# A change to a kernel

A Trainium2 kernel in raw Bass. Each change is traced through the code before it is run; then its result is given, and at the end why.

## The inputs

From the reference program:

~~~python
D_MODEL = 1024
BATCH = 1
SEQ = 1024
DEPTH = 2
DEC_BATCH = 8
DEC_SEQ = 8
PAST_LEN = 1024
PAGE_SIZE = 128
N_A_LAYERS = DEPTH // 2
N_B_LAYERS = DEPTH - N_A_LAYERS
N_HEADS = 16
HEAD_DIM = D_MODEL // N_HEADS
CONV_WIDTH = 3
D_FF = -(-8 * D_MODEL // (3 * 256)) * 256
PLE_DIM = 256
Q_BLOCK = 128
EPS = 1e-6
FORGET_BIAS_INIT = 3.0
kernel_name = "yoco_shortconv_forgetting_attn_step"
_drawn_inputs = setup_inputs
def setup_inputs(seed: int = 0) -> dict:
    key = jax.random.key(seed)
    ks = jax.random.split(key, 28)
    n_pages = PAST_LEN // PAGE_SIZE
    n_used = DEC_BATCH * n_pages
    n_pool = n_used + n_used // 4
    def nrm(k, shape, scale):
        return jax.random.normal(k, shape, jnp.float32) * scale
    return {
        'x_prompt': nrm(ks[0], (BATCH, SEQ, D_MODEL), 1.0),
        'x_sample': nrm(ks[1], (DEC_BATCH, DEC_SEQ, D_MODEL), 1.0),
        'state_conv': nrm(ks[2], (N_A_LAYERS, DEC_BATCH, CONV_WIDTH - 1, D_MODEL), 1.0),
        'cache_k': nrm(ks[3], (n_pool, PAGE_SIZE, N_HEADS, HEAD_DIM), 1.0),
        'cache_v': nrm(ks[4], (n_pool, PAGE_SIZE, N_HEADS, HEAD_DIM), 1.0),
        'cache_logf': jax.nn.log_sigmoid(FORGET_BIAS_INIT + nrm(ks[5], (n_pool, PAGE_SIZE, N_HEADS), 1.0)),
        'page_table': jax.random.permutation(ks[6], n_pool)[:n_used].reshape(DEC_BATCH, n_pages).astype(jnp.int32),
        'p_prompt': nrm(ks[7], (DEPTH, BATCH, SEQ, PLE_DIM), 1.0),
        'p_sample': nrm(ks[8], (DEPTH, DEC_BATCH, DEC_SEQ, PLE_DIM), 1.0),
        'norm_g': 1.0 + nrm(ks[9], (DEPTH, 4, D_MODEL), 0.02),
        'w_in': nrm(ks[10], (N_A_LAYERS, D_MODEL, 3 * D_MODEL), D_MODEL ** -0.5),
        'w_conv': nrm(ks[11], (N_A_LAYERS, CONV_WIDTH, D_MODEL), CONV_WIDTH ** -0.5),
        'w_out': nrm(ks[12], (N_A_LAYERS, D_MODEL, D_MODEL), D_MODEL ** -0.5),
        'g_kv': 1.0 + nrm(ks[13], (D_MODEL,), 0.02),
        'w_k': nrm(ks[14], (D_MODEL, D_MODEL), D_MODEL ** -0.5),
        'w_v': nrm(ks[15], (D_MODEL, D_MODEL), D_MODEL ** -0.5),
        'w_f': nrm(ks[16], (D_MODEL, N_HEADS), D_MODEL ** -0.5),
        'b_f': FORGET_BIAS_INIT + nrm(ks[17], (N_HEADS,), 0.1),
        'w_q': nrm(ks[18], (N_B_LAYERS, D_MODEL, D_MODEL), D_MODEL ** -0.5),
        'w_o': nrm(ks[19], (N_B_LAYERS, D_MODEL, D_MODEL), D_MODEL ** -0.5),
        'w_gate': nrm(ks[20], (DEPTH, D_MODEL, D_FF), D_MODEL ** -0.5),
        'w_up': nrm(ks[21], (DEPTH, D_MODEL, D_FF), D_MODEL ** -0.5),
        'w_down': nrm(ks[22], (DEPTH, D_FF, D_MODEL), D_FF ** -0.5),
        'w_ple': nrm(ks[23], (DEPTH, PLE_DIM, D_MODEL), PLE_DIM ** -0.5),
        'w_ple_gate': nrm(ks[24], (DEPTH, D_MODEL, D_MODEL), D_MODEL ** -0.5),
    }
def setup_inputs(seed=0):
    import zlib
    import numpy as np
    out = dict(_drawn_inputs(seed))
    spreads = {}
    factors = {'g_kv': 2.74}
    for name, (base, spread) in spreads.items():
        noise = np.random.default_rng([zlib.crc32(name.encode()), seed]).standard_normal(out[name].shape)
        drawn = base * np.exp(spread * noise) if base else spread * noise
        out[name] = __import__('jax').numpy.asarray(drawn.astype(out[name].dtype))
    for name, factor in factors.items():
        out[name] = (out[name] * factor).astype(out[name].dtype)
    return out
~~~

## The kernel

This version passes the check below. Parts that the changes do not touch are left out, as marked.

~~~python
from contextlib import ExitStack
import concourse.bass as bass
from concourse import mybir
F32 = mybir.dt.float32
F32R = mybir.dt.float32r
I32 = mybir.dt.int32
ALU = mybir.AluOpType
ACT = mybir.ActivationFunctionType
AX_X = mybir.AxisListType.X
ds = bass.ds
P = 128
D = 1024
C = D // P
SEQ = 1024
NB, NQ = 8, 8
NS = NB * NQ
T = SEQ + NS
H, DH = 16, 64
# ... lines 19 to 24 left out
TILES = [(0, 384), (384, 384), (768, T - 768)]
NT = len(TILES)
TOKB = [(128 * i, 128) for i in range(8)] + [(SEQ, NS)]
NTB = len(TOKB)
# ... lines 29 to 31 left out
SLAB0, BLK0 = {}, {}
_s = _b = 0
for _name, _ns, _nb in STAGES:
    SLAB0[_name], BLK0[_name] = _s, _b
    _s, _b = _s + _ns, _b + _nb
SLABS, BLKS = _s, _b
# ... lines 38 to 50 stand in the diff
REG = C * T * 4
B0 = 16640
A_H, A_XH, A_XL, A_Y, A_G = (B0 + i * REG for i in range(5))
# ... lines 54 to 58 left out
def trunk(nc, ins, outs):
# ... lines 60 to 66 left out
    def sb(name, shape, dt, off):
        return nc.alloc_sbuf_tensor_at(name, shape, dt, offset=off)
    h = sb("h", [P, C, T], F32, A_H)
    xs_hi = sb("xs_hi", [P, C, T], F32R, A_XH)
    xs_lo = sb("xs_lo", [P, C, T], F32R, A_XL)
# ... lines 72 to 80 left out
    zconv = sb("zconv", [P, C, T], F32, A_G)
    mix_lo = sb("mix_lo", [P, C, T], F32R, A_G)
    NPAD = SEQ + 2
    cup = sb("cup", [P, NPAD + NB * (NQ + 2)], F32, A_STG)
    cup_s = cup[:, NPAD:].rearrange("p (b t) -> p b t", b=NB)
# ... lines 86 to 93 stand in the diff
    psq = [sb(f"psq{i}", [P, T], F32, A_XL + 4352 * i) for i in range(2)]
    psq_kv = [sb(f"psq_kv{i}", [P, T], F32, A_Y + 4352 * (1 + i)) for i in range(2)]
    psq_att = [sb(f"psq_att{i}", [P, T], F32, A_G + 4352 * i) for i in range(2)]
# ... lines 97 to 110 left out
    def misc(name, shape, dt=F32):
        nonlocal off
        n = 4
        for s in shape[1:]:
            n *= s
        t = sb(name, shape, dt, off)
        off += (n + 31) // 32 * 32
        assert off <= 229344
        return t
    vecT = misc("vecT", [P, C, NVEC])
    ident = misc("ident", [P, P])
    ones = misc("ones", [P, 1])
# ... lines 123 to 129 stand in the diff
    ident_r = sb("ident_r", [P, P], F32R, off + 1024)
    wf_raw = misc("wf_raw", [P, C, H])
    wf_hi = misc("wf_hi", [P, C, H], F32R)
# ... lines 133 to 179 left out
    SSUM = {"n_ffn0": ssum, "n_kv": ssum_kv, "n_ffn1": ssum}
    PSQ = {"n_ffn0": psq, "n_kv": psq_kv, "n_ffn1": psq}
    with ExitStack() as ctx:
        psum = ctx.enter_context(nc.psum_tensor("psum", [P, 8, 512], F32))
        def sem(name):
            return ctx.enter_context(nc.semaphore(name))
        def acc(b, t):
            return psum[:, 3 * (b % 2) + t, 0:TILES[t][1]]
        raw_landed = [sem(f"raw_landed{i}") for i in range(RAWS)]
        hi_ready = sem("hi_ready")
        lo_ready = sem("lo_ready")
        slab_used = sem("slab_used")
        acc_ready = sem("acc_ready")
        acc_free = sem("acc_free")
        consts = sem("consts")
        vec_landed = sem("vec_landed")
        x_landed = [sem(f"x_landed{i}") for i in range(NTB)]
        vec_tr, vec_done = sem("vec_tr"), sem("vec_done")
        tr_ready = sem("tr_ready")
        tr_act, tr_dve = sem("tr_act"), sem("tr_dve")
# ... lines 200 to 206 stand in the diff
        y_normed, h_added = sem("y_normed"), sem("h_added")
        xs_hi_ready, xs_ready = sem("xs_hi_ready"), sem("xs_ready")
# ... lines 209 to 262 left out
        TR_X, TR_K, TR_V = 0, NTB, 2 * NTB
# ... lines 264 to 290 left out
        def ready(blk, t, two=False, second=0):
# ... lines 292 to 294 left out
                return 13, 7, 6
            return b * 21 + 10, b * 11 + 5, b * 10 + 5
# ... lines 297 to 303 stand in the diff
            return y_prompt[0, b0 * P:b1 * P, m * P:(m + 1) * P].rearrange("(b p) d -> p b d", p=P)
        def y_sample_of(m):
# ... lines 306 to 325 left out
        def _(sp):
# ... lines 327 to 350 left out
                def gate_up(g, n, i=None):
                    for u in range(4):
                        src = (wg, wu)[u % 2]
                        load(n + u, cols(src, g * (2 * P) + (u // 2) * P), C, P, i, 12)
                def down(g, n, i=None):
                    rows = wd[ds(g * (2 * P), 2 * P), :].rearrange("(k p) n -> p k n", p=P)
                    for u in range(2):
                        load(n + u, rows[:, :, u * 512:(u + 1) * 512], 2, 512, i, 12)
# ... lines 359 to 590 left out
        def _(act_e):
            A = nc.scalar.activation
            def hi(n, gain=None, i=None, per=0, multiplied=None):
                out, src = w_hi[n % HLS], raw[n % RAWS]
                if i is None:
                    act_e.wait_ge(raw_landed[n % RAWS], n // RAWS * 16 + 16)
                    if multiplied is None:
                        act_e.wait_ge(slab_used, n + 1)
                    else:
                        act_e.wait_ge(acc_ready, multiplied)
                else:
                    act_e.wait_ge(raw_landed[n % RAWS], i * (per // RAWS * 16) + (n // RAWS * 16 + 16))
                    act_e.wait_ge(slab_used, i * per + (n + 1))
                if gain is None:
                    A(out[:, :], src[:, :], ACT.Copy).then_inc(hi_ready, 1)
                else:
                    for c in range(C):
                        ins = A(out[:, c * P:(c + 1) * P], src[:, c * P:(c + 1) * P], ACT.Copy,
                                scale=vecT[:, c, gain:gain + 1])
                    ins.then_inc(hi_ready, 1)
            def hi_run(n, count, gain=None):
                for j in range(n, n + count):
                    hi(j, gain)
            def block_squares(name, src, m, done, count):
                act_e.wait_ge(done, count)
                if m >= 3:
# ... lines 617 to 649 stand in the diff
                    t0, n = TILES[t]
                    act_e.wait_ge(acc_ready, ready(b0 + m, t) if m < 6 else ready(b0 + 6, t, True, m - 6))
                    if m >= 3:
                        act_e.wait_ge(tile_summed, 21 * b + NT * (m - 3) + t + 1)
                    dst = ssum if m == 0 else squares[m % 2]
                    A(dst[:, t0:t0 + n], acc(b0 + m, t), ACT.Square).then_inc(tile_squared, 1)
                    A(y_[:, m, t0:t0 + n], acc(b0 + m, t), ACT.Copy, scale=vecT[:, m, post_row:post_row + 1])\
                        .then_inc(acc_free, 1)
                def high(t, half):
                    t0, n = TILES[t]
                    act_e.wait_ge(h_dve, 6 * b + 2 * t + half + 1)
                    for c in range(4 * half, 4 * half + 4):
                        ins = A(xs_hi[:, c, t0:t0 + n], h[:, c, t0:t0 + n], ACT.Copy,
                                scale=vecT[:, c, pre_row:pre_row + 1])
                    ins.then_inc((xs_half, xs_hi_ready)[half], 1)
                def h_squares(t, half):
# ... lines 666 to 668 left out
                    A(hsq[half][:, :, 0:n], h[:, 4 * half:4 * half + 4, t0:t0 + n], ACT.Square).then_inc(hsq_ready, 1)
# ... lines 670 to 716 left out
            def deviation(q):
                act_e.wait_ge(tok_sum, q + 1)
                c = tok_col(q)
                A(tok_dev[:, c:c + NT], psum[:, 6, c:c + NT], ACT.Sqrt, bias=eps_c[:, :], scale=1.0 / D)\
                    .then_inc(tok_std, 1)
            def keep_row(q):
# ... lines 723 to 734 stand in the diff
                act_e.wait_ge(tr_ready, 2 * g + 1)
                if tr0 == TR_V and tb < 8:
                    A(v_keys[:, tb, 0:512], psum[:, bank, :], ACT.Copy).then_inc(tr_act, 1)
                    return
# ... lines 739 to 758 stand in the diff
                    .then_inc(conv_rows_done, 1)
            act_e.wait_ge(conv_stored, 32)
            joint("out", y_mix, psq, ROW_G + 1, ROW_G + 2, SLAB0["ffn0"])
            def ffn(layer):
                name = f"ffn{layer}"
                n0, b0 = SLAB0[name], BLK0[name]
                def gate_up(n, blk, chunk, par, i=None, first=False):
                    for j in range(2):
# ... lines 767 to 769 left out
                        for t, (t0, nn) in enumerate(TILES):
# ... lines 771 to 774 left out
                            else:
                                act_e.wait_ge(acc_free, blk * NT + (ACCS + 2 * j * NT + t + 1))
                            A(sig[par][:, j, t0:t0 + nn], act[:, t0:t0 + nn], ACT.Sigmoid).then_inc(sig_ready, 1)
# ... lines 778 to 783 left out
                def down(n, i=None):
                    hi(n + 1, None, i, 12)
                    hi(n + 2, None, i, 12)
# ... lines 787 to 841 left out
            def ple(layer, last_row):
# ... lines 843 to 895 left out
                for m in range(C):
# ... lines 897 to 912 left out
                    if layer == 0 and 0 < m < C - 1:
                        block_squares("n_kv", h, m - 1, ple_added, NT * m)
                if layer == 0:
                    split_hi(NT - 1)
# ... lines 917 to 923 stand in the diff
            ins.then_inc(wf_hi_s, 1)
            hi_run(SLAB0["k"] + 3, 5, ROW_KV)
            hi_run(SLAB0["q"], 1, ROW_G + 4)
# ... lines 927 to 929 left out
            A(flog[:, :], flog[:, :], ACT.Exp, scale=-1.0).then_inc(f_act, 1)
            act_e.wait_ge(f_act, 2)
            A(flog[:, :], flog[:, :], ACT.Ln, bias=ones[0:H, :]).then_inc(f_act, 1)
# ... lines 933 to 939 left out
            A(fsum_hi[:, :], fsum[:, :], ACT.Copy).then_inc(f_act, 1)
            hi_run(SLAB0["v"] + 4, 4, ROW_KV)
            act_e.wait_ge(acc_free, ACCS + NT * (BLK0["v"] + 8))
# ... lines 943 to 1040 left out
        def _(dve):
            V = nc.vector
            def copy(out, in_):
                return V.tensor_scalar(out, in_, 1.0, None, ALU.mult)
            def lo(n, gain=None, i=None, per=0):
                part_hi, part = w_hi[n % HLS], raw[n % RAWS]
                out = w_lo[n % RAWS]
                dve.wait_ge(hi_ready, n + 1 if i is None else i * per + (n + 1))
                if gain is None:
                    V.tensor_tensor(out[:, :], part[:, :], part_hi[:, :].bitcast(F32), ALU.subtract).then_inc(lo_ready, 1)
                else:
                    for c in range(C):
                        k = slice(c * P, (c + 1) * P)
                        ins = V.scalar_tensor_tensor(out[:, k], part[:, k], vecT[:, c, gain:gain + 1],
                                                     part_hi[:, k].bitcast(F32), ALU.mult, ALU.subtract)
                    ins.then_inc(lo_ready, 1)
            def lo_run(n, count, gain=None):
                for j in range(n, n + count):
                    lo(j, gain)
            def tile_ready(blk, t, last=False, two=False, second=0):
# ... lines 1061 to 1088 stand in the diff
                if m >= 2:
                    dve.wait_ge(psq_added, summed + m - 1)
                V.tensor_tensor(SSUM[name][:, :], SSUM[name][:, :], PSQ[name][m % 2][:, :], ALU.add)\
                    .then_inc(psq_added, 1)
# ... lines 1093 to 1103 stand in the diff
                dve.wait_ge(tr_ready, 2 * g + 2)
                if tr0 == TR_V and tb < 8:
                    V.tensor_copy(v_keys[:, tb, 512:D], psum[:, bank, :]).then_inc(tr_dve, 1)
                    return
# ... lines 1108 to 1118 stand in the diff
                    m = i * 2 + u
                    mm = ds(m, 1)
                    base = i * (2 * CONV_STEPS) + u * CONV_STEPS + 1
                    done = [0]
                    def step(ins):
                        ins.then_inc(conv_step, 1)
                        done[0] += 1
                    def after(k):
                        dve.wait_ge(conv_step, base + k)
                    def f(t):
# ... lines 1129 to 1141 stand in the diff
                        ins = V.tensor_tensor(cup[:, 2 + t0:2 + t0 + np_], f(zconv[:, mm, t0:t0 + np_]),
                                              acc(3 * u + 2, t)[:, 0:np_], ALU.mult)
                        if np_ < n:
                            step(ins)
                            ins = V.tensor_tensor(cup_s[:, :, 2:], f(zconv[:, mm, SEQ:T]).rearrange("p (b t) -> p b t", b=NB),
                                                  acc(3 * u + 2, t)[:, np_:n].rearrange("p (b t) -> p b t", b=NB), ALU.mult)
# ... lines 1148 to 1154 stand in the diff
                                       cup_s[:, :, NQ:NQ + 2]))
                    zp = f(zconv[:, mm, 0:SEQ])
                    zs = f(zconv[:, mm, SEQ:T]).rearrange("p (b t) -> p b t", b=NB)
                    for k in range(3):
                        wk = vecT[:, mm, ROW_CONV + k:ROW_CONV + k + 1].rearrange("p a b -> p (a b)")
                        if k == 0:
# ... lines 1161 to 1173 stand in the diff
                    dve.wait_ge(z_hi, i * 2 + (u + 1))
                    V.tensor_tensor(f(mix_lo[:, mm, :]), f(zconv[:, mm, :]), f(mix_hi[:, mm, :]).bitcast(F32), ALU.subtract)\
# ... lines 1176 to 1207 left out
            def joint(name, y_, squares, pre_row, xs0):
# ... lines 1209 to 1216 left out
                def scaled(t, half):
# ... lines 1218 to 1220 left out
                    dve.wait_ge(acc_free, ACCS + ready(b0 + 6, t, True, 1))
                    rb = psum[:, 7, 0:n].rearrange("p (o n) -> p o n", o=1).broadcast_to([P, 4, n])
                    V.tensor_tensor(y_[:, k, t0:t0 + n], y_[:, k, t0:t0 + n], rb, ALU.mult).then_inc(y_scaled, 1)
# ... lines 1224 to 1228 left out
                def low(t, chunks=range(C)):
# ... lines 1230 to 1232 left out
                    if chunks[-1] == C - 1:
                        dve.wait_ge(xs_hi_ready, xs0 + t + 1)
                    for c in chunks:
                        ins = V.scalar_tensor_tensor(xs_lo[:, c, t0:t0 + n], h[:, c, t0:t0 + n],
                                                     vecT[:, c, pre_row:pre_row + 1],
                                                     xs_hi[:, c, t0:t0 + n].bitcast(F32), ALU.mult, ALU.subtract)
# ... lines 1239 to 1245 stand in the diff
                            sum_tile(m, t)
                def h_sums(t):
                    n, done = TILES[t][1], 15 * b + 5 * t
                    for half in range(2):
# ... lines 1250 to 1252 left out
                        dve.wait_ge(hsq_summed, done + 2 * half + 1)
# ... lines 1254 to 1257 left out
                        dve.wait_ge(hsq_summed, done + 4)
# ... lines 1259 to 1357 left out
                def down(slab, blk, i=None):
                    for s in range(2):
                        lo(slab + s + 1, None, i, 12)
                        if s == 0:
                            dve.wait_ge(acc_free, blk * NT + ACCS)
                        for m in range(4):
                            for t in range(NT):
                                down_added(blk, 4 * s + m, t)
# ... lines 1366 to 1411 left out
            def ple(layer):
# ... lines 1413 to 1462 left out
                for m in range(C):
                    if m and n0 + m + 1 < SLABS:
                        lo_run(n0 + m + 1, 1, ROW_KV if n0 + m + 1 == SLAB0["k"] else None)
                    for t, (t0, n) in enumerate(TILES):
# ... lines 1467 to 1469 left out
                        dve.wait_ge(acc_free, ACCS + g + 1)
# ... lines 1471 to 1486 left out
            ple(0)
            def kv_scale(t):
# ... lines 1489 to 1498 stand in the diff
                    return
                dve.wait_ge(wf_hi_s, 1)
# ... lines 1501 to 1505 left out
            for t, (t0, n) in enumerate(TILES):
                dve.wait_ge(f_acc, t + 1)
                V.tensor_tensor(fz[:, t0:t0 + n], psum[0:H, 6 + t % 2, 0:n], rbB[0:H, t0:t0 + n], ALU.mult).then_inc(f_z, 1)
# ... lines 1509 to 1676 left out
        def _(pe):
# ... lines 1678 to 1682 left out
            def slab(n, i=None, per=0):
                pe.wait_ge(lo_ready, n + 1 if i is None else i * per + (n + 1))
            def weights(n, k):
                return w_hi[n % HLS][:, k], w_lo[n % RAWS][:, k]
# ... lines 1687 to 1700 left out
            def block8(blk, par, sl, xh, xl, xs0=None, after_tile=None, behind_pair=None):
                for t, (t0, n) in enumerate(TILES):
                    if behind_pair is None:
                        pe.wait_ge(acc_free, blk * NT + (t + 1))
                    else:
                        pe.wait_ge(acc_free, (blk - behind_pair) * NT + (2 * t + behind_pair + 1))
                    if xs0 is not None:
                        tile_in_parts([(acc(par, t), sl)], xh, xl, xs0, t)
                    else:
                        for c in range(C):
                            wh, wl = weights(sl, slice(c * P, (c + 1) * P))
                            ins = three(acc(par, t), wh, wl, xh[:, c, t0:t0 + n], xl[:, c, t0:t0 + n],
                                        c == 0, c == C - 1)
                        ins.then_inc(acc_ready, 1)
                    if after_tile:
                        after_tile(par, t)
            def transposes_in(tr0, src_of):
                for tb, (t0, n) in enumerate(TOKB):
                    g = tr0 + tb
                    if g >= 3:
                        pe.wait_ge(tr_act, g - 2)
                        pe.wait_ge(tr_dve, g - 2)
                    for half in range(2):
# ... lines 1724 to 1766 stand in the diff
                    block8(i * 6 + u, u, u, xs_hi, xs_lo, XS0["in"])
            def plain(name, xh, xl, xs0=None, after=None, start=0, stop=C, after_tile=None):
                for m in range(start, stop):
# ... lines 1770 to 1775 left out
            for t, (t0, n) in enumerate(TILES):
                pe.wait_ge(acc_free, BLK0["out"] * NT + (t + 1))
                for c in range(C - 1):
                    wh, wl = weights(SLAB0["out"], slice(c * P, (c + 1) * P))
# ... lines 1780 to 1782 left out
            for t, (t0, n) in enumerate(TILES):
                wh, wl = weights(SLAB0["out"], slice((C - 1) * P, C * P))
                three(acc(0, t), wh, wl, mix_hi[:, C - 1, t0:t0 + n], mix_lo[:, C - 1, t0:t0 + n],
                      False, True).then_inc(acc_ready, 1)
# ... lines 1787 to 1834 left out
            def first_pair(layer):
# ... lines 1836 to 1850 left out
                for t in range(NT):
# ... lines 1852 to 1866 left out
                    if t < 2:
                        pe.wait_ge(xs_ready, xs0 + t + 1)
# ... lines 1869 to 1876 left out
            def ffn(layer):
                name = f"ffn{layer}"
                n0, b0, c0 = SLAB0[name], BLK0[name], layer * 22
                def pre_rows(u, t):
                    if u == 2:
# ... lines 1882 to 1892 stand in the diff
                    pe.wait_ge(p_landed, 16 * NTB * (layer + 1))
# ... lines 1894 to 1899 left out
                    for tb in range(2 * k, min(2 * k + 2, NTB)):
                        n = TOKB[tb][1]
                        for c in range(2):
                            c0_ = 2 * P * c + P * (tb % 2)
# ... lines 1904 to 1913 stand in the diff
                                for c in range(2):
                                    wh, wl = weights(n + s, slice(c * 512 + m * P, c * 512 + (m + 1) * P))
                                    ins = three(acc(m, t), wh, wl, hid_hi[par][:, c, t0:t0 + nn], hid_lo[par][:, c, t0:t0 + nn],
                                                c == 0, c == 1)
# ... lines 1918 to 1930 stand in the diff
                def embedded(m, t):
                    (t0, n), g = TILES[t], emb_item(layer, m, t)
                    pe.wait_ge(acc_free, g + 1)
                    for c in range(2):
                        wh, wl = weights(n0 - 2 + m // 4, slice(c * 512 + (m % 4) * P, c * 512 + (m % 4 + 1) * P))
                        ins = three(item_bank(g, t), wh, wl, pT_hi[:, c, t0:t0 + n], pT_lo[:, c, t0:t0 + n], c == 0, c == 1)
                    ins.then_inc(acc_ready, 1)
# ... lines 1938 to 1960 left out
                for m in range(1, C):
                    slab(n0 + m)
                    for t, (t0, n) in enumerate(TILES):
                        g = gate_item(layer, m, t)
                        pe.wait_ge(acc_free, g + 1)
                        for c in range(C):
                            wh, wl = weights(n0 + m, slice(c * P, (c + 1) * P))
# ... lines 1968 to 1988 left out
            ffn(0)
# ... lines 1990 to 2001 stand in the diff
                for c in range(C):
# ... lines 2003 to 2010 left out
            def key_row(tb):
# ... lines 2012 to 2019 left out
                pe.wait_ge(tr_act, g)
# ... lines 2021 to 2246 left out
    arrays, ins, outs = {}, [], []
# ... lines 2248 to 2256 left out
~~~

## The check

Each version is built for the chip and then run in the instruction-level simulator with its race detector on. The run must end, and the outputs must be finite and agree with the reference within bounds. A version can fail by a data race, a semaphore race, a deadlock, NaN or inf, wrong values, a read of memory that it has not written, or a refusal by the build. The simulator fills memory that was never written with NaN and refuses most reads of bytes that still belong to an earlier tile.

## Change 1, to the kernel above

~~~diff
--- before.py
+++ after.py
@@ -38,13 +38,9 @@
 RAWS = 3
 HLS = 2
 ACCS = 2 * NT
-PRE = [("pre", 0), ("pre", 1), ("pre", 2)]
-POST = [("post", 0), ("post", 1), ("post", 2)]
-STEP0 = {"n_in": 0, "n_kv": 3}
 TOKS = 3 * NT
 PGRPS = (NTB + 1) // 2
 XS0 = {"in": 0, "ffn0": 3, "pg0": 6, "kvq": 9, "o": 12, "ffn1": 15, "pg1": 18}
-SQ0 = {"n_in": 0}
 PSQ0 = {"n_ffn0": (0, 0), "n_kv": (7, 5), "n_ffn1": (15, 12)}
 JOINT = {"out": 0, "o": 1}
 ROW_G, ROW_KV, ROW_CONV, ROW_STATE, NVEC = 0, 8, 9, 12, 28
@@ -86,8 +82,7 @@
     x_nat = sb("x_nat", [P, 8, D], F32, A_Y)
     xs_nat = sb("xs_nat", [NS, D], F32, A_STG)
     vec_nat = sb("vec_nat", [NVEC, D], F32, A_STG + 4096)
-    xn = [sb(f"xn{i}", [P, C, 384], F32, A_G + 12288 * i) for i in range(2)]
-    sqp = [sb(f"sqp{i}", [P, 2, 384], F32, A_G + 24576 + 3072 * i) for i in range(2)]
+    x_square = [sb(f"x_square{i}", [P, D], F32, A_G + 4096 * i) for i in range(2)]
     rbB = sb("rbB", [P, T], F32, A_RB)
     ssum = sb("ssum", [P, T], F32, A_STG)
     ssum_kv = sb("ssum_kv", [P, T], F32, A_Y)
@@ -123,7 +118,10 @@
     eps_c = misc("eps_c", [P, 1])
     tok_dev = misc("tok_dev", [P, TOKS * NT])
     tok_inv = misc("tok_inv", [P, TOKS * NT])
-    warm = misc("warm", [P, 4])
+    warm = misc("warm", [P, 5])
+    x_sum = misc("x_sum", [P, NTB])
+    x_dev = misc("x_dev", [P, NTB])
+    x_inv = misc("x_inv", [P, NTB])
     convT = misc("convT", [P, C, 2 + 2 * NB])
     causal = sb("causal", [P, P], F32, off)
     causal_r = sb("causal_r", [P, P], F32R, off + 512)
@@ -200,7 +198,8 @@
         rows_stored = [sem(f"rows_stored{i}") for i in range(2)]
         psq_ready, psq_added = sem("psq_ready"), sem("psq_added")
         post_sum = sem("post_sum")
-        sq_ready, sq_used = sem("sq_ready"), sem("sq_used")
+        x_zero, x_squared = sem("x_zero"), sem("x_squared")
+        x_std, x_ready, x_row, x_kept = sem("x_std"), sem("x_ready"), sem("x_row"), sem("x_kept")
         std_ready, rb_ready, rb_used = sem("std_ready"), sem("rb_ready"), sem("rb_used")
         y_gained = sem("y_gained")
         last_squared, last_summed = sem("last_squared"), sem("last_summed")
@@ -297,7 +296,8 @@
         def st_mid(b, first):
             n, na, nv = st_before(b)
             return (n + 8, na + 4, nv + 4) if first else (n + 11, na + 6, nv + 5)
-        CONV_STEPS = 14
+        CONV_STEPS = 15
+        X_BANK = (0, 2, 4, 6, 1, 4, 6, 1, 4)
         def y_block(tb):
             return min(tb * P, T - P)
         def y_rows_of(m, b0, b1):
@@ -617,33 +617,13 @@
                     act_e.wait_ge(psq_added, PSQ0[name][1] + m - 2)
                 dst = SSUM[name] if m == 0 else PSQ[name][m % 2]
                 A(dst[:, :], src[:, m, :], ACT.Square).then_inc(psq_ready, 1)
-            def norm(name, seq, between=None):
-                s0, pending = STEP0[name], None
-                for k, (kind, t) in enumerate(seq):
-                    s = s0 + k
-                    t0, n = TILES[t]
-                    if between and k == NT - 1:
+            def key_norm(between):
+                for t, (t0, n) in enumerate(TILES):
+                    if t == NT - 1:
                         between()
-                    if kind == "post":
-                        act_e.wait_ge(post_sum, t + 1)
-                    else:
-                        for j in range(4):
-                            q = SQ0[name] + 4 * t + j
-                            act_e.wait_ge(sq_used, q + 1)
-                            A(sqp[q % 2][:, :, 0:n], h[:, 2 * j:2 * j + 2, t0:t0 + n], ACT.Square)\
-                                .then_inc(sq_ready, 1)
-                        act_e.wait_ge(sq_used, 2 + SQ0[name] + 4 * t + 4)
-                    A(psum[:, 6 + s % 2, 0:n], psum[:, 6 + s % 2, 0:n], ACT.Sqrt, bias=eps_c[:, :], scale=1.0 / D)\
+                    act_e.wait_ge(post_sum, t + 1)
+                    A(psum[:, 6 + t % 2, 0:n], psum[:, 6 + t % 2, 0:n], ACT.Sqrt, bias=eps_c[:, :], scale=1.0 / D)\
                         .then_inc(std_ready, 1)
-                    if pending is not None:
-                        pending()
-                        pending = None
-                    if kind == "pre":
-                        def pending(s=s, t=t, t0=t0, n=n):
-                            act_e.wait_ge(rb_used, s + 1)
-                            A(xs_hi[:, :, t0:t0 + n], xn[t % 2][:, :, 0:n], ACT.Copy).then_inc(xs_hi_ready, 1)
-                if pending is not None:
-                    pending()
             def joint(name, y_, squares, post_row, pre_row, ffn_slab):
                 b, n0, b0 = JOINT[name], SLAB0[name], BLK0[name]
                 def take(m, t):
@@ -723,12 +703,34 @@
                 t0, n = TILES[q % NT]
                 act_e.wait_ge(row_ready, q + 1)
                 A(rbB[:, t0:t0 + n], psum[:, 7, 0:n], ACT.Copy).then_inc(row_kept, 1)
-            def take_in():
-                for tb, (t0, n) in enumerate(TOKB):
-                    act_e.wait_ge(tr_ready, 2 * (TR_X + tb) + 1)
-                    bank = 2 * (tb % 3)
-                    A(h[:, 0:4, t0:t0 + n], psum[:, bank, :].rearrange("p (c t) -> p c t", c=4)[:, :, 0:n], ACT.Copy)\
-                        .then_inc(tr_act, 1)
+            def take_in(tb):
+                t0, n = TOKB[tb]
+                act_e.wait_ge(tr_ready, 2 * (TR_X + tb) + 1)
+                A(h[:, 0:4, t0:t0 + n], psum[:, X_BANK[tb], :].rearrange("p (c t) -> p c t", c=4)[:, :, 0:n], ACT.Copy)\
+                    .then_inc(tr_act, 1)
+            def x_high(t):
+                t0, n = TILES[t]
+                act_e.wait_ge(tr_act, 3 * t + 3)
+                act_e.wait_ge(tr_dve, 3 * t + 3)
+                for c in range(C):
+                    ins = A(xs_hi[:, c, t0:t0 + n], h[:, c, t0:t0 + n], ACT.Copy, scale=vecT[:, c, ROW_G:ROW_G + 1])
+                ins.then_inc(xs_hi_ready, 1)
+            def x_squares(t):
+                for tb in range(3 * t, 3 * t + 3):
+                    n = TOKB[tb][1]
+                    src = x_nat[:, tb, :] if tb < 8 else xs_nat[:, :]
+                    if tb > 1:
+                        act_e.wait_ge(x_squared, tb - 1)
+                    A(x_square[tb % 2][0:n, :], src, ACT.Square, accum_out=x_sum[0:n, tb:tb + 1]).then_inc(x_squared, 1)
+                act_e.wait_ge(x_squared, 3 * t + 3)
+                if t == NT - 1:
+                    act_e.wait_ge(x_zero, 1)
+                A(x_dev[:, 3 * t:3 * t + 3], x_sum[:, 3 * t:3 * t + 3], ACT.Sqrt, bias=eps_c[:, :], scale=1.0 / D)\
+                    .then_inc(x_std, 1)
+            def x_row_kept(t):
+                t0, n = TILES[t]
+                act_e.wait_ge(x_row, t + 1)
+                A(rbB[:, t0:t0 + n], psum[:, 6 + t % 2, 0:n], ACT.Copy).then_inc(x_kept, 1)
             def row(tr0, tb, bank=None):
                 g, r, n = tr0 + tb, ROWS0[tr0] + tb, TOKB[tb][1]
                 bank = 2 * (g % 3) if bank is None else bank
@@ -739,20 +741,33 @@
                 if r >= 2:
                     act_e.wait_ge(rows_stored[r % 2], 16 * (r // 2))
                 A(rows_out[r % 2][0:n, 0:512], psum[0:n, bank, :], ACT.Copy).then_inc(tr_act, 1)
-            take_in()
+            act_e.wait_ge(consts, 3)
+            A(warm[:, 4:5], eps_c[:, :], ACT.Sqrt)
+            for tb in range(3):
+                take_in(tb)
+                if tb < 2:
+                    hi(tb)
             act_e.wait_ge(vec_tr, 1)
             A(vecT[:, :, :].rearrange("p c n -> p (c n)"), psum[:, 6, 0:C * NVEC], ACT.Copy).then_inc(vec_done, 1)
-            act_e.wait_ge(tr_dve, NTB)
-            hi_run(0, 1)
-            norm("n_in", PRE)
+            act_e.wait_ge(vec_done, 1)
+            x_high(0)
+            for tb in range(3, 7):
+                take_in(tb)
+            x_high(1)
+            take_in(7)
+            take_in(8)
+            x_high(2)
+            for t in range(NT):
+                x_squares(t)
+            for t in range(NT):
+                x_row_kept(t)
             with act_e.Fori(0, C // 2) as i:
                 for u in range(2):
                     for j in range(3):
-                        hi(3 * u + j + 1, None, i, 6)
+                        hi(3 * u + j + 2, None, i, 6)
                     act_e.wait_ge(conv_step, i * (2 * CONV_STEPS) + (u + 1) * CONV_STEPS)
                     m = i * 2 + u
                     A(mix_hi[:, ds(m, 1), :], zconv[:, ds(m, 1), :], ACT.Copy).then_inc(z_hi, 1)
-            hi_run(SLAB0["out"] + 1, 1)
             for j in range(2):
                 act_e.wait_ge(conv_tr, j + 1)
                 A(conv_rows[:, 512 * j:512 * j + 512], psum[0:2 + 2 * NB, 6 + j, :], ACT.Copy)\
@@ -917,7 +932,7 @@
                     block_squares("n_kv", h, C - 1, ple_added, NT * C)
             ple(0, ffn(0))
             hi_run(SLAB0["k"] + 1, 1, ROW_KV)
-            norm("n_kv", POST, between=lambda: hi(SLAB0["k"] + 2, ROW_KV))
+            key_norm(lambda: hi(SLAB0["k"] + 2, ROW_KV))
             act_e.wait_ge(wf_landed, 32)
             for c in range(C):
                 ins = A(wf_hi[:, c, :], wf_raw[:, c, :], ACT.Copy, scale=vecT[:, c, ROW_KV:ROW_KV + 1])
@@ -1061,28 +1076,6 @@
                 dve.wait_ge(acc_ready, ready(blk, t, two, second))
                 if last:
                     dve.sem_inc(slab_used, 1)
-            def norm(name, seq, pre_row, xs0):
-                s0, pending = STEP0[name], None
-                for k, (kind, t) in enumerate(seq):
-                    s = s0 + k
-                    t0, n = TILES[t]
-                    rb = psum[:, 6 + s % 2, 0:n]
-                    dve.wait_ge(std_ready, s + 1)
-                    V.reciprocal(rb, rb).then_inc(rb_ready, 1)
-                    if t == 2:
-                        dve.wait_ge(xs_ready, xs0 + 1)
-                    dve.wait_ge(rb_ready, s + 1)
-                    for c in range(C):
-                        ins = V.scalar_tensor_tensor(xn[t % 2][:, c, 0:n], h[:, c, t0:t0 + n],
-                                                     vecT[:, c, pre_row:pre_row + 1], rb, ALU.mult, ALU.mult)
-                    ins.then_inc(rb_used, 1)
-                    if pending is not None:
-                        pending()
-                    def pending(t=t, t0=t0, n=n):
-                        dve.wait_ge(xs_hi_ready, xs0 + t + 1)
-                        V.tensor_tensor(xs_lo[:, :, t0:t0 + n], xn[t % 2][:, :, 0:n], xs_hi[:, :, t0:t0 + n].bitcast(F32),
-                                        ALU.subtract).then_inc(xs_ready, 1)
-                pending()
             def add_squares(name, m):
                 squared, summed = PSQ0[name]
                 dve.wait_ge(psq_ready, squared + m + 1)
@@ -1093,11 +1086,22 @@
             dve.sem_inc(acc_free, ACCS)
             dve.sem_inc(slab_used, HLS)
             dve.sem_inc(hid_ready, NT)
-            for tb, (t0, n) in enumerate(TOKB):
+            def take_in(tb):
+                t0, n = TOKB[tb]
                 dve.wait_ge(tr_ready, 2 * (TR_X + tb) + 2)
-                bank = 2 * (tb % 3) + 1
-                V.tensor_copy(h[:, 4:8, t0:t0 + n], psum[:, bank, :].rearrange("p (c t) -> p c t", c=4)[:, :, 0:n])\
+                V.tensor_copy(h[:, 4:8, t0:t0 + n], psum[:, X_BANK[tb] + 1, :].rearrange("p (c t) -> p c t", c=4)[:, :, 0:n])\
                     .then_inc(tr_dve, 1)
+            def x_low(t):
+                t0, n = TILES[t]
+                dve.wait_ge(tr_dve, 3 * t + 3)
+                dve.wait_ge(xs_hi_ready, XS0["in"] + t + 1)
+                for c in range(C):
+                    ins = V.scalar_tensor_tensor(xs_lo[:, c, t0:t0 + n], h[:, c, t0:t0 + n], vecT[:, c, ROW_G:ROW_G + 1],
+                                                 xs_hi[:, c, t0:t0 + n].bitcast(F32), ALU.mult, ALU.subtract)
+                ins.then_inc(xs_ready, 1)
+            def x_inverse(t):
+                dve.wait_ge(x_std, t + 1)
+                V.reciprocal(x_inv[:, 3 * t:3 * t + 3], x_dev[:, 3 * t:3 * t + 3]).then_inc(x_ready, 1)
             def row(tr0, tb, bank=None):
                 g, r, n = tr0 + tb, ROWS0[tr0] + tb, TOKB[tb][1]
                 bank = 2 * (g % 3) + 1 if bank is None else bank
@@ -1108,11 +1112,20 @@
                 if r >= 2:
                     dve.wait_ge(rows_stored[r % 2], 16 * (r // 2))
                 V.tensor_copy(rows_out[r % 2][0:n, 512:D], psum[0:n, bank, :]).then_inc(tr_dve, 1)
-            dve.wait_ge(vec_done, 1)
-            lo_run(0, 1)
-            dve.wait_ge(tr_act, NTB)
-            dve.wait_ge(tr_dve, NTB)
-            norm("n_in", PRE, ROW_G + 0, XS0["in"])
+            V.memset(x_sum[:, :], 0.0).then_inc(x_zero, 1)
+            for tb in range(6):
+                take_in(tb)
+                if tb < 2:
+                    lo(tb)
+            x_low(0)
+            for tb in range(6, NTB):
+                take_in(tb)
+            x_low(1)
+            x_low(2)
+            for t in range(NT):
+                x_inverse(t)
+            dve.wait_ge(acc_ready, 2 * NT)
+            dve.wait_ge(x_kept, NT)
             V.memset(cup[:, 0:2], 0.0).then_inc(conv_step, 1)
             with dve.Fori(0, C // 2) as i:
                 for u in range(2):
@@ -1129,13 +1142,15 @@
                         return t.rearrange("p o t -> p (o t)")
                     blk = i * 6 + 3 * u
                     for part, dst in enumerate((bgate, zconv)):
-                        lo(3 * u + part + 1, None, i, 6)
                         for t, (t0, n) in enumerate(TILES):
                             tile_ready(blk + part, t, t == NT - 1)
-                            copy(f(dst[:, mm, t0:t0 + n]), acc(3 * u + part, t)).then_inc(acc_free, 1)
-                    lo(3 * u + 3, None, i, 6)
+                            V.tensor_tensor(f(dst[:, mm, t0:t0 + n]), acc(3 * u + part, t), rbB[:, t0:t0 + n], ALU.mult)\
+                                .then_inc(acc_free, 1)
+                        lo(3 * u + part + 2, None, i, 6)
                     dve.wait_ge(conv_step, base)
                     dve.wait_ge(acc_free, blk * NT + (ACCS + 2 * NT))
+                    step(V.tensor_tensor(f(zconv[:, mm, :]), f(zconv[:, mm, :]), rbB[:, :], ALU.mult))
+                    after(1)
                     for t, (t0, n) in enumerate(TILES):
                         tile_ready(blk + 2, t, t == NT - 1)
                         np_ = min(t0 + n, SEQ) - t0
@@ -1148,7 +1163,7 @@
                         ins.then_inc(acc_free, 1)
                     step(copy(cup_s[:, :, 0:2], f(vecT[:, mm, ROW_STATE:ROW_STATE + 2 * NB])
                                        .rearrange("p (b t) -> p b t", b=NB)))
-                    after(2)
+                    after(3)
                     dve.wait_ge(acc_free, blk * NT + (ACCS + 3 * NT))
                     step(copy(f(convT[:, mm, 0:2]), cup[:, SEQ:SEQ + 2]))
                     step(copy(f(convT[:, mm, 2:]).rearrange("p (b t) -> p b t", b=NB),
@@ -1161,13 +1176,14 @@
                             step(V.tensor_scalar(zp, cup[:, 0:SEQ], wk, None, ALU.mult))
                             step(V.tensor_scalar(zs, cup_s[:, :, 0:NQ], wk, None, ALU.mult))
                         else:
-                            after(4 + 2 * k)
+                            after(5 + 2 * k)
                             step(V.scalar_tensor_tensor(zp, cup[:, k:k + SEQ], wk, zp, ALU.mult, ALU.add))
                             step(V.scalar_tensor_tensor(zs, cup_s[:, :, k:k + NQ], wk, zs, ALU.mult, ALU.add))
-                    after(10)
+                    lo(3 * u + 4, None, i, 6)
+                    after(11)
                     step(V.tensor_tensor(f(zconv[:, mm, 0:544]), f(zconv[:, mm, 0:544]), f(bgate[:, mm, 0:544]), ALU.mult))
                     step(V.tensor_tensor(f(zconv[:, mm, 544:T]), f(zconv[:, mm, 544:T]), f(bgate[:, mm, 544:T]), ALU.mult))
-                    assert done[0] == 12
+                    assert done[0] == 13
                     dve.sem_inc(conv_step, 1)
                     after(CONV_STEPS - 1)
                     dve.sem_inc(conv_step, 1)
@@ -1239,7 +1255,8 @@
                     if chunks[-1] == C - 1:
                         ins.then_inc(xs_ready, 1)
                 for m in range(6):
-                    lo(n0 + m + 1)
+                    if name == "o" or m:
+                        lo(n0 + m + 1)
                     for t in range(NT):
                         tile_ready(b0 + m, t, t == NT - 1)
                         if m:
@@ -1489,10 +1506,9 @@
                 t0, n = TILES[t]
                 if t == 0:
                     tile_ready(BLK0["k"], 2, True)
-                k = STEP0["n_kv"] + t
-                dve.wait_ge(std_ready, k + 1)
-                V.reciprocal(rbB[:, t0:t0 + n], psum[:, 6 + k % 2, 0:n]).then_inc(rb_ready, 1)
-                dve.wait_ge(rb_ready, k + 1)
+                dve.wait_ge(std_ready, t + 1)
+                V.reciprocal(rbB[:, t0:t0 + n], psum[:, 6 + t % 2, 0:n]).then_inc(rb_ready, 1)
+                dve.wait_ge(rb_ready, t + 1)
                 dve.sem_inc(rb_used, 1)
             def forget_weights(m):
                 if m != 1:
@@ -1724,43 +1740,87 @@
                         for c in range(4):
                             ins = src_of(tb, t0, n, half, c, 2 * (g % 3) + half)
                         ins.then_inc(tr_ready, 1)
-            def norm(name, seq, take=None):
-                all_ones = ones[:, 0:1].broadcast_to([P, P])
-                for k, (kind, t) in enumerate(seq):
-                    if take is not None and k not in take:
-                        continue
-                    s = STEP0[name] + k
-                    t0, n = TILES[t]
-                    if s >= 2:
-                        pe.wait_ge(rb_used, s - 1)
-                    out = psum[:, 6 + s % 2, 0:n]
-                    if kind == "post":
-                        pe.wait_ge(psq_added, PSQ0[name][1] + C - 1)
-                        M(out, all_ones, SSUM[name][:, t0:t0 + n], start=True, stop=True).then_inc(post_sum, 1)
-                        continue
-                    for j in range(4):
-                        q = SQ0[name] + 4 * t + j
-                        pe.wait_ge(sq_ready, q + 1)
-                        M(out, all_ones, sqp[q % 2][:, 0, 0:n], start=j == 0, stop=False)
-                        M(out, all_ones, sqp[q % 2][:, 1, 0:n], start=False, stop=j == 3).then_inc(sq_used, 1)
-            pe.sem_inc(sq_used, 2)
+            def key_sums(t):
+                t0, n = TILES[t]
+                if t >= 2:
+                    pe.wait_ge(rb_used, t - 1)
+                pe.wait_ge(psq_added, PSQ0["n_kv"][1] + C - 1)
+                M(psum[:, 6 + t % 2, 0:n], ones[:, 0:1].broadcast_to([P, P]), ssum_kv[:, t0:t0 + n], start=True,
+                  stop=True).then_inc(post_sum, 1)
+            def x_in(tb):
+                n = TOKB[tb][1]
+                src = x_nat[:, tb, :] if tb < 8 else xs_nat[:, :]
+                pe.wait_ge(x_landed[tb], 16)
+                if tb == 3:
+                    pe.wait_ge(vec_done, 1)
+                elif tb > 3:
+                    pe.wait_ge(tr_act, tb - 2)
+                    pe.wait_ge(tr_dve, tb - 2)
+                for half in range(2):
+                    for c in range(4):
+                        f0 = (4 * half + c) * P
+                        ins = nc.tensor.transpose(psum[:, X_BANK[tb] + half, c * P:c * P + n], src[:, f0:f0 + P],
+                                                  ident[0:n, 0:n])
+                    ins.then_inc(tr_ready, 1)
+            def x_inverse_row(t):
+                pe.wait_ge(x_ready, t + 1)
+                if t == 0:
+                    pe.wait_ge(tr_act, NTB)
+                    pe.wait_ge(tr_dve, NTB)
+                elif t == 2:
+                    pe.wait_ge(x_kept, 1)
+                for j in range(3):
+                    n = TOKB[3 * t + j][1]
+                    ins = M(psum[:, 6 + t % 2, j * P:j * P + n], x_inv[0:n, 3 * t + j:3 * t + j + 1].broadcast_to([n, P]),
+                            ident[0:n, 0:n], start=True, stop=True)
+                ins.then_inc(x_row, 1)
+            def start_high(u, t):
+                t0, n = TILES[t]
+                pe.wait_ge(acc_free, u * NT + t + 1)
+                if t:
+                    pe.wait_ge(tr_act, NTB)
+                    pe.wait_ge(tr_dve, NTB)
+                for c in range(C):
+                    wh, wl = weights(u, slice(c * P, (c + 1) * P))
+                    M(acc(u, t), wh, xs_hi[:, c, t0:t0 + n], start=c == 0, stop=False)
+                    M(acc(u, t), wl, xs_hi[:, c, t0:t0 + n], start=False, stop=False)
+            def start_low(u, t):
+                t0, n = TILES[t]
+                for c in range(C):
+                    wh, _ = weights(u, slice(c * P, (c + 1) * P))
+                    ins = M(acc(u, t), wh, xs_lo[:, c, t0:t0 + n], start=False, stop=c == C - 1)
+                ins.then_inc(acc_ready, 1)
             pe.wait_ge(consts, 4)
-            def x_in(tb, t0, n, half, c, bank):
-                src = x_nat[:, tb, :] if tb < 8 else xs_nat[:, :]
-                if half == 0 and c == 0:
-                    pe.wait_ge(x_landed[tb], 16)
-                f0 = (4 * half + c) * P
-                return nc.tensor.transpose(psum[:, bank, c * P:c * P + n], src[:, f0:f0 + P], ident[0:n, 0:n])
-            transposes_in(TR_X, x_in)
+            for tb in range(3):
+                x_in(tb)
             pe.wait_ge(vec_landed, 64)
             for c in range(C):
                 ins = nc.tensor.transpose(psum[:, 6, c * NVEC:(c + 1) * NVEC], vec_nat[:, c * P:(c + 1) * P],
                                           ident[0:NVEC, 0:NVEC])
             ins.then_inc(vec_tr, 1)
-            pe.wait_ge(vec_done, 1)
-            pe.wait_ge(tr_act, NTB)
-            pe.wait_ge(tr_dve, NTB)
-            norm("n_in", PRE)
+            for tb in range(3, 6):
+                x_in(tb)
+            slab(0)
+            for t in range(NT):
+                pe.wait_ge(xs_hi_ready, XS0["in"] + t + 1)
+                start_high(0, t)
+                if t == 0:
+                    for tb in range(6, NTB):
+                        x_in(tb)
+                    slab(1)
+                start_high(1, t)
+                pe.wait_ge(xs_ready, XS0["in"] + t + 1)
+                start_low(0, t)
+                start_low(1, t)
+            for t in range(NT):
+                x_inverse_row(t)
+            for u in range(2, 6):
+                slab(u)
+                block8(u, u, u, xs_hi, xs_lo, XS0["in"])
+            with pe.Fori(1, C // 2) as i:
+                for u in range(6):
+                    slab(u, i, 6)
+                    block8(i * 6 + u, u, u, xs_hi, xs_lo, XS0["in"])
             with pe.Fori(0, C // 2) as i:
                 for u in range(6):
                     slab(u, i, 6)
@@ -1882,11 +1942,11 @@
                         token_rows(TOKS * layer + NT + t)
                         if t < NT - 1:
                             pre_sums(layer, t + 1)
-                def gate_up(n, blk, i=None, first=False):
+                def gate_up(n, blk, first=False):
                     if first:
                         first_pair(layer)
                     for u in range(2 if first else 0, 4):
-                        slab(n + u, i, 12)
+                        slab(n + u)
                         block8(blk + u, u, n + u, xs_hi, xs_lo, None, pre_rows if first else None,
                                u - 2 if first else None)
                 def p_turned(k):
@@ -1904,10 +1964,10 @@
                             ins = nc.tensor.transpose(psum[:, 6 + k % 2, c0_:c0_ + n], p_nat[0:n, tb, c * P:(c + 1) * P],
                                                       ident[0:n, 0:n])
                     ins.then_inc(p_tr, 1)
-                def down(n, blk, chunks, par, i=None, last=False):
+                def down(n, blk, chunks, par, last=False):
                     pe.wait_ge(hid_ready, chunks * NT + NT)
                     for s in range(2):
-                        slab(n + s, i, 12)
+                        slab(n + s)
                         for m in range(4):
                             for t, (t0, nn) in enumerate(TILES):
                                 pe.wait_ge(acc_free, blk * NT + ((4 * s + m) * NT + t + 1))
@@ -1918,13 +1978,11 @@
                                 ins.then_inc(acc_ready, 1)
                             if last and 4 * s + m < PGRPS:
                                 p_turned(4 * s + m)
-                gate_up(n0, b0, None, True)
-                with pe.Fori(0, 5) as i:
-                    gate_up(n0 + 4, i * 24 + (b0 + 4), i)
-                    down(n0 + 8, i * 24 + (b0 + 8), i * 4 + (c0 + 2), 0, i)
-                    gate_up(n0 + 10, i * 24 + (b0 + 16), i)
-                    down(n0 + 14, i * 24 + (b0 + 20), i * 4 + (c0 + 4), 1, i)
-                down(n0 + 64, b0 + 124, c0 + 22, 0, None, True)
+                gate_up(n0, b0, True)
+                for g in range(10):
+                    gate_up(n0 + 6 * g + 4, b0 + 12 * g + 4)
+                    down(n0 + 6 * g + 8, b0 + 12 * g + 8, c0 + 2 * g + 2, g % 2)
+                down(n0 + 64, b0 + 124, c0 + 22, 0, True)
             def ple(layer):
                 n0, b0 = SLAB0[f"pg{layer}"], BLK0[f"pg{layer}"]
                 q = TOKS * layer + 2 * NT
@@ -1990,12 +2048,13 @@
             ple(0)
             def kv_squares(m, t):
                 if m == 1 and t == 0:
-                    norm("n_kv", POST, (0, 1))
+                    key_sums(0)
+                    key_sums(1)
                 elif m == 1 and t == 1:
-                    norm("n_kv", POST, (2,))
+                    key_sums(2)
             plain("k", xs_hi, xs_lo, XS0["kvq"], after_tile=kv_squares)
             pe.wait_ge(wf_lo_s, 1)
-            pe.wait_ge(rb_used, STEP0["n_kv"] + NT)
+            pe.wait_ge(rb_used, NT)
             for t, (t0, n) in enumerate(TILES):
                 if t == 2:
                     pe.wait_ge(f_z, 1)
~~~

### Trace

1. The hunks, in order.
- Constants: `PRE`, `POST`, `STEP0`, `SQ0` go. `XS0` stays.
- Buffers: `xn` and `sqp` go; `x_square` (2 × 4096 bytes at `A_G`) comes.
- Misc: `warm` grows to 5; `x_sum`, `x_dev`, `x_inv` (each [P, 9]) come.
- Semaphores: `sq_ready`/`sq_used` go; `x_zero`, `x_squared`, `x_std`, `x_ready`, `x_row`, `x_kept` come.
- `CONV_STEPS` 14 to 15; `X_BANK` added.
- ACT: `norm` becomes `key_norm`; `take_in(tb)`, `x_high`, `x_squares`, `x_row_kept`; slab splits in the conv loop shift by one.
- DVE: `norm` goes; `take_in`, `x_low`, `x_inverse`; the conv loop multiplies by `rbB` and runs its `lo` calls later; `joint` skips one `lo`; `kv_scale` reindexed.
- PE: `norm` goes; `key_sums`, `x_in`, `x_inverse_row`, `start_high`, `start_low`; blocks 0 and 1 by hand, 2 to 5 unrolled, then `pe.Fori(1, C // 2)`, then the context line `pe.Fori(0, C // 2)`.
- PE ffn: the Fori of 5 becomes a Python loop of 10.
- PE key path: `key_sums(0..2)`, `rb_used` reindexed.

2. Transpose banks. By tb the pairs are (0,1), (2,3), (4,5), (6,7), (1,2), (4,5), (6,7), (1,2), (4,5), and the vector transpose takes bank 6. tb 3 waits `vec_done` 1. tb 4 waits for 2 takes, which frees banks 0 to 3; tb 5 waits for 3, freeing (4,5); tb 6 for 4; tb 7 for 5; tb 8 for 6. Every reuse from tb 4 on is covered by `pe.wait_ge(tr_act, tb - 2)` and its `tr_dve` twin.

3. Can `start_high` write a bank that a transpose still owns? t = 0 uses `acc(0, 0)` = bank 0 and `acc(1, 0)` = bank 3. `xs_hi_ready` 1 follows `x_high(0)`, which waits 3 on both `tr_act` and `tr_dve`, so tb 0 and tb 1 are out. For t > 0 both waits are `NTB`. Bank 0's open accumulation is not touched by tb 6 to 8, which use banks 6, 7, 1, 2, 4, 5.

4. Can the new prologue lock up? DVE takes tb 0 to 5 before `x_low(0)`; PE issues tb 0 to 5 before `slab(0)`. ACT's `hi(0)`, `hi(1)` follow takes 0 and 1, and DVE's `lo(0)`, `lo(1)` match. ACT takes 0 to 2, then posts `vec_done`, then `x_high(0)`, and PE reaches tb 6 after that. PE's wait on `xs_ready` 1 is met by `x_low(0)`, which stands before DVE's `take_in(6)`. No cycle shows.

5. Unwritten bytes in `x_sum`: tile 8 has 64 rows, so column 8 of partitions 64 to 127 comes only from `V.memset(x_sum[:, :], 0.0)`. `x_squares(2)` waits `x_zero` 1 before its Sqrt. The accumulator writes for t = 0 come earlier than that wait, but ACT has already waited on `tr_dve` 9, raised by DVE instructions queued behind the memset; the Trainium skill's PSUM page calls the VectorE queue strict FIFO. `x_inverse_row` uses only `x_inv[0:n, ...]`, with n = 64 for tb 8.

6. Reused SBUF. `x_square` shares `A_G` with `zconv`, and `xs_nat` shares `A_STG` with `cup`. DVE waits `x_kept` 3 before the cup memset and before any conv write. `x_kept` follows `x_row`, which follows `x_ready`, `x_std` and the waited `x_squared`, and the transposes are covered by `tr_*` 9. That closes it.

7. Conv steps: one scaling of `zconv`, the first of the two cup pieces in the last tile (by `step(ins)`; the second raises `acc_free`, like the other tiles' ends), the state copy, and so on. The assertion now says 13, and two `sem_inc` calls give 15 = `CONV_STEPS`. The `after` numbers shift by one throughout.

8. Slab order. ACT splits n = 3u + j + 2, i.e. 2 to 7 per trip; with i = 3 the last are 24 and 25. DVE does `lo` 3u+2, 3u+3, 3u+4, the same 2 to 7. So `out`'s first two slabs (24, 25) are made in the loop, matching the removed `hi_run(SLAB0["out"] + 1, 1)` and the skipped `lo` at m = 0.

9. The PE block count. The projections have C × 3 = 24 blocks: blocks 0 and 1 by `start_high`/`start_low`, blocks 2 to 5 by `for u in range(2, 6)`, blocks 6 to 23 by `with pe.Fori(1, C // 2)` (3 trips × 6). That is all 24, and DVE's `Fori(0, C // 2)` reads exactly 24. Is the old loop gone? The hunk ends with `with pe.Fori(0, C // 2) as i:`, `for u in range(6):`, `slab(u, i, 6)` as unmarked lines, and the next printed line is `block8(i * 6 + u, u, u, xs_hi, xs_lo, XS0["in"])`. The hunk header claims 87 new lines; counted with those three lines the text comes to 87. So the old loop stays, and PE issues blocks 0 to 23 a second time, 24 blocks that no engine consumes.

10. What gates the second pass? First trip, i = 0, u = 0: `pe.wait_ge(lo_ready, 1)` was met long ago. `block8(0, ...)` waits `acc_free` ≥ 0·3 + t + 1, i.e. 1 to 3; DVE put 6 there at the start. `xs_ready` reached 3 already. Nothing in these waits is new.

11. State at that moment. The last real block is 23, whose tile t waits `acc_free` ≥ 69 + t + 1 = 70 to 72. With the initial 6, 72 means 66 reads done: blocks 0 to 21. Block 22 (par 4, banks 0 to 2) may therefore be unread by DVE, and so may block 23 (banks 3 to 5). The second pass writes `acc(0, 0)`, bank 0, with a starting matmul, while DVE's read of block 22 in the same bank waits only for an `acc_ready` that PE has already raised. No wait orders this write after that read. The Trainium skill's PSUM page says a TensorE write and a VectorE read on one bank and quadrant at the same time is a collision that the chip does not arbitrate.

12. The same pass reads `w_hi[u % 2]` and `w_lo[u % 3]` on waits for old counts, while ACT and DVE rewrite those slots with slabs 24 and 25 for `out`. `hi(n)` is released by `slab_used`, which DVE raises for the real blocks only, so the rewrite is not ordered with the second pass's reads either.

13. Would it hang instead? The repeated pass waits only up to `acc_free` 72 and `lo_ready` 24, both reached, so PE runs through. Its 72 extra `acc_ready` increments release later DVE and ACT waits early, all from PE, so the damage goes on as early reads of accumulators rather than as a stop. Wrong values would also follow.

14. Remaining places. `key_norm` and `key_sums` use banks 6 + t % 2 with counts from 1; `rb_used` t − 1 = 1 gates t = 2. The ffn loop gives bases n0 + 6g + 4 and b0 + 12g + 4 up to g = 9: n0 + 58 and b0 + 112, with `down` at n0 + 62 and b0 + 116, then n0 + 64 and b0 + 124. These agree with the old five double trips.

15. Weighing. The prologue's riskiest reuse closes with the `tr_*` and `x_kept` waits. The retained projection loop does not close: its bank 0 write and its weight reads have no order against DVE and ACT. This is expected to be met first as a data race, ahead of the wrong values that it would also cause.

Verdict before the run: it fails with a data race (chance of passing: 3 in 100).

### Result

The version failed with a data race.

~~~text
RaceCondition: Single-core race (core 0)
READ(w_hi0_59) without proper synchronization with prior op WRITE(w_hi0_59) which is Activation instruction #82, but this READ is only synchronized with Activation instructions through #81.
Prior Instruction I-2631 : ACT Activation wait:S[slab_used]>=R[Activation_tmp_2628] out=[dt.float32r@w_hi0_59_set:[[1024, 128], [1, 1024]]] in=[dt.float32@raw0_56_set:[[1024, 128], [1, 1024]], 0, 1, 0] func=ActivationFunctionType.Copy  update:S[hi_ready]++1
Current Instruction I-10976 :  PE Matmult wait:S[xs_hi_ready]>=1 out=[dt.float32@psum_set:[[4096, 128], [1, 384]]] in=[dt.float32r@xs_hi_50_set:[[8704, 128], [1, 384]], dt.float32r@w_hi0_59_set:[[1024, 128], [1, 128]]] start_tensor_calc=True stop_tensor_calc=False tile_size=(128, 128) tile_position=(0, 0) 
~~~

## Trying a fix

Steps 9, 10 and 12 found it: the kept `pe.Fori(0, C // 2)` matmul waits only for `xs_hi_ready` 1. It reads `w_hi0` while Activation #82, counted as slab 24's `hi` (#81 is slab 23's), rewrites it. Removing the repeated loop leaves the 24 blocks DVE consumes.

~~~diff
--- before.py
+++ after.py
@@ -1822,8 +1822,4 @@
                     slab(u, i, 6)
                     block8(i * 6 + u, u, u, xs_hi, xs_lo, XS0["in"])
-            with pe.Fori(0, C // 2) as i:
-                for u in range(6):
-                    slab(u, i, 6)
-                    block8(i * 6 + u, u, u, xs_hi, xs_lo, XS0["in"])
             def plain(name, xh, xl, xs0=None, after=None, start=0, stop=C, after_tile=None):
                 for m in range(start, stop):
~~~

With the repeat gone, PE issues blocks 0 to 23 once, so `acc_ready` rises by 72 for the projections and `out` starts on slab 24 with the counts that DVE and ACT expect. No slot is read on an old `lo_ready` count. The risk is a second fault hidden until now, in the conv steps, the `out` hand-over or the reindexed key path; the printed counts there agree, so passing is likely. Chance of passing: 86 in 100.

The patched version passed the check.

The run confirms that the repeated loop was the fault: without it the check passes. The patched version was not run on a chip. One wording is false: the repeated matmul does not wait "only for `xs_hi_ready` 1"; before it come `slab`'s `lo_ready` 1 and `block8`'s `acc_free` 1, both long met. That `out` starts on slab 24 rests on `STAGES`, whose lines are left out; the pass agrees with it. The patch cures the fault and gives up nothing of the change. No run tested the other hunks alone.

## Why change 1 failed

A read must be synchronized with the last write of the bytes; that rule comes from the message. Before the change the loop was the only pass, and `slab` made each block wait for its own split.

A chip would be harmed too (not run): nothing orders the weights, and the repeat also overwrites accumulators and raises 72 extra `acc_ready`.

The trace in hindsight. Step 9 decided it, finding the old loop in the unmarked lines; step 12 named the pair reported. Step 11's bank 0 hazard rests on sound counts (72 − 6 = 66 reads, 22 blocks), but the message names the weight read, so that pair was not the one reported; the patched version lacks it with the loop.

One slip, step 12: "which DVE raises for the real blocks only". DVE also runs `dve.sem_inc(slab_used, HLS)`, adding 2 at the start, so slab 24's wait for 25 is met at the 23rd block, block 22.

Step 13's run-through rests on `tile_in_parts`, left out. The patched version's pass settles the doubts on the prologue, conv and ffn hunks together, for the simulator.

To carry over. When trips of a loop are peeled or a new loop takes over its range, check that the old loop is removed or cut to the trips that are left, and count the blocks issued by the producer against those its consumers take.
